# Output projection's last slab: new PSUM bank layout for its two halves and for the transposes and statistics of the final two feature tiles

A Trainium2 kernel in raw Bass, reviewed for correctness before it was run.

## The reference

~~~python
import math
import jax, jax.numpy as jnp
from jax import lax
import numpy as np
D_MODEL = 1024
BATCH = 1
SEQ = 512
DEPTH = 1
N_META = 16
BLOCK = 128
PAD = BLOCK - N_META
HEAD_DIM = 64
N_HEADS_A = 8
N_KV_A = 2
GROUP_A = N_HEADS_A // N_KV_A
WINDOW = 128
N_HEADS_B = 8
T5_BUCKETS = 32
T5_MAX_DIST = 128
PEER_HEADS = 8
PEER_NKEYS = 128
PEER_EXPERTS = PEER_NKEYS * PEER_NKEYS
PEER_DQ = 256
PEER_TOPK = 16
PEER_CHUNK = 128
LN_EPS = 1e-5
NEG = -1e30
DEEPNORM_ALPHA = (2 * DEPTH) ** 0.25
DEEPNORM_BETA = (8 * DEPTH) ** -0.25
FORGET_BIAS = 3.0
W_QA = N_HEADS_A * HEAD_DIM
W_KA = N_KV_A * HEAD_DIM
W_B = N_HEADS_B * HEAD_DIM
IN_SIZES = (W_QA, W_KA, W_KA, W_B, W_B, W_B, N_HEADS_B, D_MODEL, D_MODEL)
IN_VALUE_COLS = (False, False, True, False, False, True, False, False, False)
IN_COLS = W_QA + 2 * W_KA + 3 * W_B + N_HEADS_B + 2 * D_MODEL
kernel_name = 'hybrid_swa_fox_peer_block'
def layer_norm(x, g, b):
    xf = x.astype(jnp.float32)
    mu = jnp.mean(xf, axis=-1, keepdims=True)
    xc = xf - mu
    var = jnp.mean(xc * xc, axis=-1, keepdims=True)
    y = xc * lax.rsqrt(var + LN_EPS) * g.astype(jnp.float32) + b.astype(jnp.float32)
    return y.astype(x.dtype)
def t5_bucket(n):
    max_exact = T5_BUCKETS // 2
    nf = jnp.maximum(n, 1).astype(jnp.float32)
    large = max_exact + (jnp.log(nf / max_exact) / math.log(T5_MAX_DIST / max_exact)
                         * (T5_BUCKETS - max_exact)).astype(jnp.int32)
    large = jnp.minimum(large, T5_BUCKETS - 1)
    return jnp.where(n < max_exact, n, large)
def sliding_window_attention(q, k, v, sinks, rel_table):
    B, P = q.shape[0], q.shape[1]
    nb = P // BLOCK
    qb = q.reshape(B, nb, BLOCK, N_KV_A, GROUP_A, HEAD_DIM)
    kb = k.reshape(B, nb, BLOCK, N_KV_A, HEAD_DIM)
    vb = v.reshape(B, nb, BLOCK, N_KV_A, HEAD_DIM)
    def with_prev(t):
        prev = jnp.pad(t, ((0, 0), (1, 0), (0, 0), (0, 0), (0, 0)))[:, :-1]
        return jnp.concatenate([prev, t], axis=2)
    kk, vv = with_prev(kb), with_prev(vb)
    s = jnp.einsum('bnqhgd,bnkhd->bnhgqk', qb, kk).astype(jnp.float32) * (HEAD_DIM ** -0.5)
    qi = jnp.arange(BLOCK)[:, None] + BLOCK
    kj = jnp.arange(2 * BLOCK)[None, :]
    dist = qi - kj
    bias = rel_table[t5_bucket(jnp.maximum(dist, 0))]
    bias = bias.reshape(BLOCK, 2 * BLOCK, N_KV_A, GROUP_A).transpose(2, 3, 0, 1).astype(jnp.float32)
    kabs = jnp.arange(nb)[:, None] * BLOCK - BLOCK + kj
    valid = (dist >= 0) & (dist < WINDOW) & (kabs[:, None, :] >= PAD)
    s = jnp.where(valid[None, :, None, None], s + bias, NEG)
    sink = jnp.broadcast_to(
        sinks.reshape(N_KV_A, GROUP_A)[None, None, :, :, None, None].astype(jnp.float32),
        s.shape[:-1] + (1,))
    p = jax.nn.softmax(jnp.concatenate([s, sink], axis=-1), axis=-1)[..., :-1]
    o = jnp.einsum('bnhgqk,bnkhd->bnqhgd', p.astype(v.dtype), vv)
    return o.reshape(B, P, N_HEADS_A * HEAD_DIM)
def forgetting_attention(q, k, v, log_f):
    B, P = q.shape[0], q.shape[1]
    nb = P // BLOCK
    c = jnp.cumsum(log_f, axis=1).transpose(0, 2, 1)
    outs = []
    for n in range(nb):
        q0, q1 = n * BLOCK, (n + 1) * BLOCK
        s = jnp.einsum('bqhd,bkhd->bhqk', q[:, q0:q1], k[:, :q1]).astype(jnp.float32) * (HEAD_DIM ** -0.5)
        s = s + (c[:, :, q0:q1, None] - c[:, :, None, :q1])
        qidx = jnp.arange(q0, q1)[:, None]
        kidx = jnp.arange(q1)[None, :]
        valid = (kidx <= qidx) & (kidx >= PAD)
        p = jax.nn.softmax(jnp.where(valid, s, NEG), axis=-1)
        outs.append(jnp.einsum('bhqk,bkhd->bqhd', p.astype(v.dtype), v[:, :q1]))
    return jnp.concatenate(outs, axis=1).reshape(B, P, N_HEADS_B * HEAD_DIM)
def mixer_sublayer(h, w_in, b_in, sinks, rel_table, w_pa, w_pb, w_o):
    B, L, _ = h.shape
    z = h @ w_in + b_in
    offs = np.cumsum(IN_SIZES)[:-1].tolist()
    qa, ka, va, qb, kb, vb, fb, ga, gb = jnp.split(z, offs, axis=-1)
    def heads(t, n_heads):
        t = jnp.pad(t, ((0, 0), (PAD, 0), (0, 0)))
        return t.reshape(B, PAD + L, n_heads, HEAD_DIM)
    log_f = jnp.pad(jax.nn.log_sigmoid(fb.astype(jnp.float32)), ((0, 0), (PAD, 0), (0, 0)))
    oa = sliding_window_attention(heads(qa, N_HEADS_A), heads(ka, N_KV_A), heads(va, N_KV_A),
                                  sinks, rel_table)[:, PAD:]
    ob = forgetting_attention(heads(qb, N_HEADS_B), heads(kb, N_HEADS_B), heads(vb, N_HEADS_B),
                              log_f)[:, PAD:]
    merged = jax.nn.sigmoid(ga) * (oa @ w_pa) + jax.nn.sigmoid(gb) * (ob @ w_pb)
    return merged @ w_o
def peer_ffn(h, w_q, sub_keys, u, v):
    B, L, D = h.shape
    T = B * L
    n_chunks = -(-T // PEER_CHUNK)
    xt = jnp.pad(h.reshape(T, D), ((0, n_chunks * PEER_CHUNK - T), (0, 0))).reshape(n_chunks, PEER_CHUNK, D)
    K = PEER_TOPK
    def chunk(xc):
        q = (xc @ w_q).reshape(PEER_CHUNK, PEER_HEADS, 2, PEER_DQ // 2)
        sc = jnp.einsum('chpd,hpkd->chpk', q, sub_keys).astype(jnp.float32)
        top_s, top_i = lax.top_k(sc, K)
        cand = top_s[:, :, 0, :, None] + top_s[:, :, 1, None, :]
        best_s, best_flat = lax.top_k(cand.reshape(PEER_CHUNK, PEER_HEADS, K * K), K)
        ia = jnp.take_along_axis(top_i[:, :, 0], best_flat // K, axis=-1)
        ib = jnp.take_along_axis(top_i[:, :, 1], best_flat % K, axis=-1)
        expert = ia * PEER_NKEYS + ib
        g = jax.nn.softmax(best_s, axis=-1).astype(xc.dtype)
        u_sel = u[expert]
        v_sel = v[expert]
        a = jax.nn.gelu(jnp.einsum('cd,chkd->chk', xc, u_sel), approximate=False) * g
        return jnp.einsum('chk,chkd->cd', a, v_sel)
    out = lax.map(chunk, xt)
    return out.reshape(n_chunks * PEER_CHUNK, D)[:T].reshape(B, L, D)
def setup_inputs(seed: int = 0) -> dict:
    key = jax.random.key(seed)
    ks = jax.random.split(key, 24)
    f32 = jnp.float32
    D = D_MODEL
    beta = DEEPNORM_BETA
    nrm = lambda k, shape, s: jax.random.normal(k, shape, f32) * s
    x = nrm(ks[0], (BATCH, SEQ, D), 1.0)
    meta_tokens = nrm(ks[1], (N_META, D), 1.0)
    emb_ln_g = 1.0 + nrm(ks[2], (D,), 0.02)
    emb_ln_b = nrm(ks[3], (D,), 0.02)
    rel_bias = nrm(ks[4], (T5_BUCKETS, N_HEADS_A), 0.5)
    in_keys = jax.random.split(ks[5], len(IN_SIZES))
    w_in = jnp.concatenate(
        [nrm(kk, (DEPTH, D, n), D ** -0.5 * (beta if isv else 1.0))
         for kk, n, isv in zip(in_keys, IN_SIZES, IN_VALUE_COLS)], axis=-1)
    b_in = nrm(ks[6], (DEPTH, IN_COLS), 0.02)
    f0 = W_QA + 2 * W_KA + 3 * W_B
    b_in = b_in.at[:, f0:f0 + N_HEADS_B].add(FORGET_BIAS)
    attn_sinks = nrm(ks[7], (DEPTH, N_HEADS_A), 0.5)
    w_pa = nrm(ks[8], (DEPTH, W_QA, D), W_QA ** -0.5 * beta)
    w_pb = nrm(ks[9], (DEPTH, W_B, D), W_B ** -0.5 * beta)
    w_o = nrm(ks[10], (DEPTH, D, D), D ** -0.5 * beta)
    ln1_g = 1.0 + nrm(ks[11], (DEPTH, D), 0.02)
    ln1_b = nrm(ks[12], (DEPTH, D), 0.02)
    peer_wq = nrm(ks[13], (DEPTH, D, PEER_HEADS * PEER_DQ), D ** -0.5)
    peer_subkeys = nrm(ks[14], (DEPTH, PEER_HEADS, 2, PEER_NKEYS, PEER_DQ // 2), (PEER_DQ // 2) ** -0.5)
    peer_u = nrm(ks[15], (DEPTH, PEER_EXPERTS, D), D ** -0.5 * beta)
    peer_v = nrm(ks[16], (DEPTH, PEER_EXPERTS, D), beta)
    ln2_g = 1.0 + nrm(ks[17], (DEPTH, D), 0.02)
    ln2_b = nrm(ks[18], (DEPTH, D), 0.02)
    return {'x': x, 'meta_tokens': meta_tokens, 'emb_ln_g': emb_ln_g, 'emb_ln_b': emb_ln_b,
            'rel_bias': rel_bias, 'w_in': w_in, 'b_in': b_in, 'attn_sinks': attn_sinks,
            'w_pa': w_pa, 'w_pb': w_pb, 'w_o': w_o, 'ln1_g': ln1_g, 'ln1_b': ln1_b,
            'peer_wq': peer_wq, 'peer_subkeys': peer_subkeys, 'peer_u': peer_u, 'peer_v': peer_v,
            'ln2_g': ln2_g, 'ln2_b': ln2_b}
def reference(x, meta_tokens, emb_ln_g, emb_ln_b, rel_bias, w_in, b_in, attn_sinks, w_pa, w_pb, w_o,
              ln1_g, ln1_b, peer_wq, peer_subkeys, peer_u, peer_v, ln2_g, ln2_b):
    B = x.shape[0]
    meta = jnp.broadcast_to(meta_tokens[None].astype(x.dtype), (B, N_META, D_MODEL))
    h = layer_norm(jnp.concatenate([meta, x], axis=1), emb_ln_g, emb_ln_b)
    for l in range(DEPTH):
        y = mixer_sublayer(h, w_in[l], b_in[l], attn_sinks[l], rel_bias, w_pa[l], w_pb[l], w_o[l])
        h = layer_norm(DEEPNORM_ALPHA * h + y, ln1_g[l], ln1_b[l])
        y = peer_ffn(h, peer_wq[l], peer_subkeys[l], peer_u[l], peer_v[l])
        h = layer_norm(DEEPNORM_ALPHA * h + y, ln2_g[l], ln2_b[l])
    return h[:, N_META:]
_drawn_inputs = setup_inputs
def setup_inputs(seed=0):
    import zlib
    import numpy as np
    out = dict(_drawn_inputs(seed))
    spreads = {}
    factors = {'meta_tokens': 21.143,
     'rel_bias': 3.852,
     'attn_sinks': 64.0,
     'ln2_g': 8.243,
     'ln2_b': 8.334}
    for name, (base, spread) in spreads.items():
        noise = np.random.default_rng([zlib.crc32(name.encode()), seed]).standard_normal(out[name].shape)
        drawn = base * np.exp(spread * noise) if base else spread * noise
        out[name] = __import__('jax').numpy.asarray(drawn.astype(out[name].dtype))
    for name, factor in factors.items():
        out[name] = (out[name] * factor).astype(out[name].dtype)
    return out
~~~

## The kernel before

This version failed with a data race:

~~~text
PsumBankConflict: PSUM bank conflict (core 0): DVE READ(psS) and the earlier PE WRITE(psS) both use PSUM bank 2, partitions 0-31, and nothing orders them: the earlier instruction is PE instruction #2011 and engine DVE is only synchronized with PE instructions through #1990. Two engines may not access one 2048-byte PSUM bank within the same 32-partition quadrant at the same time, reads included and whether or not their bytes overlap (here partitions 0-127 on PE and 0-127 on DVE): the bank is one single-ported RAM per partition and the hardware does not arbitrate. On trn2 the NEFF runs to completion and NRT reports TRAINIUM_NC_ERROR_TYPE_PSUM_COLLISION (NRT_EXEC_COMPLETED_WITH_ERR, code 1004), a colliding read can return corrupted data and a colliding Activation or DVE write is mostly dropped; measured for every pairing of a PE write, an Activation read or write and a DVE read or write in one block, clean across quadrants and across banks. Order the two with a semaphore wait, or put them on different banks. (neuron-cc's scheduler fences such pairs, in a pass concourse does not run; Tile serializes the accesses to each PSUM bank.)
Prior Instruction I-13233 :  PE Matmult out=[dt.float32@psS_set+1280:[[2048, 128], [1, 256]]] in=[dt.float32r@m_hi_set+2816:[[4096, 128], [1, 256]], dt.float32r@lo_set+1664:[[4096, 128], [1, 128]]] start_tensor_calc=False stop_tensor_calc=False tile_size=(128, 128) tile_position=(0, 0) 
[cut]
~~~

Parts that the change does not touch are left out, as marked.

~~~python
from contextlib import ExitStack
import numpy as np
import concourse.bass as bass
from concourse import mybir
P = 128
D = 1024
SEQ = 512
META = 16
COLS = SEQ + META
HALF = COLS // 2
KT = D // P
NBLK = SEQ // P
HEADS = 8
HD = 64
NKEYS = 128
TOPK = 16
BUCKETS = 32
EPS = 1e-5
ALPHA = 2.0 ** 0.25
NEG = -1e30
LOWEST = -3.0e38
GATE_SCALE = 2.0 ** 15
RING = 4
N_PROJ = 18
B_GATE = N_PROJ + 1
QUAD = 32
N_EARLY = 3
N_MERGE = 24
N_OUT = 8
N_PQ = 16
FIRST_MERGE = N_PROJ
N_GATE = 2 * KT - 1
SIDE_GATES = N_GATE - 2
FIRST_MIX = FIRST_MERGE + 2 * KT
FIRST_OUT = FIRST_MERGE + N_MERGE
FIRST_PQ = FIRST_OUT + N_OUT
FIRST_U = FIRST_PQ + N_PQ
FIRST_V = FIRST_U + NKEYS
UNITS = 2 * NBLK * HEADS
EXTRA = 16
PARTS = P // EXTRA
DENSE = SEQ - P - EXTRA
LAST = FIRST_V + NKEYS
PADDED = 64
CHUNK = 8
BATCHES = DENSE // CHUNK
STORED = 16
STORES = DENSE // STORED
STORE_PARTS = 4
VGROUP = 8
GATE_PARTS = 4
HALF_SEQ = 256
PART = -(-23 // GATE_PARTS)
GATHERS = 7
SLOTS = HEADS * TOPK
MORE = SLOTS // PARTS
COLUMNS = SLOTS + MORE
NEAR, FAR_COLS = 4, 4
CANDS = NEAR * TOPK + (TOPK - NEAR) * FAR_COLS
DECODE = [4, 16, 48, 84]
TURN = [None, 21, 57, 93]
BATCH_AT = [23 + 2 * b for b in range(16)] + [59 + 2 * b for b in range(16)] + [95 + b for b in range(14)]
LOW_BY_ACT = 32
GATE_AT = [at + (3 if b < LOW_BY_ACT else 2) for b, at in enumerate(BATCH_AT)]
SEARCHES = sorted([(FIRST_PQ + 4 + 2 * h, FIRST_PQ + 5 + 2 * h, 0, h) for h in range(HEADS)] +
# ... lines 66 to 68 left out
UNIT_FIRST = [first for first, _, _, _ in SEARCHES]
UNIT_SECOND = [second for _, second, _, _ in SEARCHES]
DOT, AXPY = 0, 1
HALF_SLOTS = SLOTS // 2
ITEMS = ([(DOT, j) for j in range(HALF_SLOTS)] +
# ... lines 74 to 78 left out
DOTS_DONE = [max(i + 1 for i, it in enumerate(ITEMS) if it == (DOT, j)) for j in range(COLUMNS)]
COEF = 16
FIRST_ROWS = 0
# ... lines 82 to 112 left out
AHEAD = 3
ITEMS_AT = [0]
# ... lines 115 to 120 left out
ALU = mybir.AluOpType
ACT = mybir.ActivationFunctionType
AX = mybir.AxisListType
C_ID, C_MASK, C_IOTA, C_IOTA16, C_EPS, C_ONE, C_SUM = 0, 128, 256, 384, 400, 401, 402
C_COLS = 402 + EXTRA
# ... lines 126 to 158 left out
PAIRED = UNITS // 2
STEPS = [(u, u + 1) for u in range(0, PAIRED, 2)] + [(u,) for u in range(PAIRED, UNITS)]
N_STEPS = len(STEPS)
# ... lines 162 to 167 left out
TILES = [3] * 24 + [2] * 8 + [3, 3, 3, 3, 2, 2, 1, 2] + [2, 2, 1, 0, 2, 2, 2, 2]
def tiles_before(s):
    return sum(TILES[:s])
def slab_ended(s):
    done, before = tiles_before(s + 1) // KT, tiles_before(s) // KT
    return done - 1 if 0 <= s < N_STEPS and done > before else None
def paired_step(s):
    return s >= NBLK
def meta_slot(s, i):
    return (s // 2 % 2, s % 2) if paired_step(s) else (s % 2, i)
def block_ended(s):
    return STEPS[s][-1] // HEADS if 0 <= s < N_STEPS and STEPS[s][-1] % HEADS == HEADS - 1 else None
def build(nc, x, meta, consts, buckets, outside, norm_cols, b_cols, rel_bias, sinks, w_forget, w_proj, w_merge, w_out,
          w_pq, subkeys, u_exp, v_exp, u_rows, norm_rows, out):
    ctx = ExitStack()
    with ctx:
        def sem(name):
            return ctx.enter_context(nc.semaphore(name))
        def place(stack, **specs):
            return [stack.enter_context(nc.sbuf_tensor(n, s, t)) for n, (s, t) in specs.items()]
# ... lines 188 to 201 left out
        with ExitStack() as s:
            late_gates, = place(s, late_gates=([P, N_GATE - N_GATE // 2, SEQ], F32))
        acc, = place(ctx, acc=([P, KT, SEQ], F32))
        with ExitStack() as s:
            xin, xT = place(s, xin=([P, 5, D], F32), xT=([P, 2, COLS], F32))
            stats, mv, rs, meta_sum = place(s, stats=([P, 5, 12], F32), mv=([P, 5, 2], F32), rs=([P, 5, 5], F32),
                                  meta_sum=([META, 3], F32))
        with ExitStack() as s:
            vT, logf = place(s, vT=([P, 5, COLS], F32), logf=([HEADS, 6, COLS], F32))
        with ExitStack() as s:
            oT_hi, oT_lo = place(s, oT_hi=([P, 2, 4, SEQ], F32R), oT_lo=([P, 2, 4, SEQ], F32R))
            with ExitStack() as t:
                kaT, qbT, kbT = place(t, kaT=([P, COLS], F32), qbT=([P, 4, SEQ], F32), kbT=([P, 4, COLS], F32))
                vN, vM = place(t, vN=([P, NBLK, 640], F32), vM=([META, 640], F32))
                ckB, cq = place(t, ckB=([P, HEADS, COLS], F32), cq=([P, NBLK, HEADS], F32))
                pexp, pT, pM = place(t, pexp=([P, 2, COLS], F32), pT=([P, 3, SEQ], F32), pM=([META, 2, 2, P], F32))
                nmax, rsum, sexp, snk = place(t, nmax=([P, UNITS], F32), rsum=([P, 2, UNITS], F32),
                                              sexp=([P, UNITS], F32), snk=([P, 2, HEADS], F32))
                with ExitStack() as v:
                    relb, buck, wrow = place(v, relb=([BUCKETS, HEADS], F32), buck=([BUCKETS, 3 * P], F32),
                                             wrow=([HEADS, 2, 3 * P], F32))
                early_gates, = place(t, early_gates=([P, N_GATE // 2, SEQ], F32))
            gate, mix = place(s, gate=([P, 2, 2, SEQ], F32), mix=([P, 2, 2, SEQ], F32))
            m_hi, m_lo = place(s, m_hi=([P, KT, SEQ], F32R), m_lo=([P, KT, SEQ], F32R))
            r_tok, = place(s, r_tok=([P, NBLK, D], F32))
        with ExitStack() as s:
            stats1, mv1, rs1 = place(s, stats1=([P, NBLK, 30], F32), mv1=([P, NBLK, 2], F32), rs1=([P, 5, NBLK], F32))
        with ExitStack() as s:
            h_row, y_row = place(s, h_row=([P, D], F32), y_row=([P, D], F32))
            y_more, = place(s, y_more=([P, D], F32))
            dots, coef, idx, g_row = place(s, dots=([P, COLUMNS], F32), coef=([P, COLUMNS], F32),
                                           idx=([P, COLUMNS], U32), g_row=([P, COLUMNS], F32))
            idx_last, = place(s, idx_last=([P, SLOTS], U32))
            keys, best, gsum = place(s, keys=([P, 2, SLOTS], F32), best=([P, 2, SLOTS], F32), gsum=([P, 3, HEADS], F32))
            iabT, gT_hi, gT_lo, iota_h = place(s, iabT=([P, P // CHUNK, 2, CHUNK], F16), gT_hi=([P, P], F16),
                                                   gT_lo=([P, P], F32), iota_h=([P, NKEYS, 2], F16))
            stats2, mv2, rs2 = place(s, stats2=([P, NBLK, 12], F32), mv2=([P, NBLK, 2], F32), rs2=([P, 5, NBLK], F32))
            with ExitStack() as t:
                now, rest, cand, topv = place(t, now=([P, 2, 2, NKEYS], F32), rest=([P, 2 * NKEYS], F32),
                                              cand=([P, CANDS], F32), topv=([P, 2, TOPK], F32))
                topi, flat, pos = place(t, topi=([P, 2, 2, SLOTS], U32), flat=([P, 2, SLOTS], U32), pos=([P, 4, SLOTS], U32))
                posh, far, toph, iota_t = place(t, posh=([P, 4, SLOTS], F16), far=([P, SLOTS], F16), toph=([P, 2, SLOTS, 2], F16),
                                           iota_t=([P, TOPK, TOPK], F16))
            with ExitStack() as t:
                gel_in, = place(t, gel_in=([P, RING, DENSE], F32))
            place(s, top_space=([P, 2904], F32))
            gelu, = place(s, gelu=([P, RING, DENSE], F32))
            with ExitStack() as t:
# ... lines 250 to 254 left out
                hotAB, hotG_hi, hotG_lo = place(
                    t, hotAB=([P, 2, CHUNK, NKEYS, 2], F16),
                    hotG_hi=([P, 2, CHUNK // 2, NKEYS, 2], F16), hotG_lo=([P, 2, CHUNK // 2, NKEYS, 2], F16))
                gates, = place(t, gates=([P, 2, NKEYS, STORED], F32))
            with ExitStack() as t:
                act_t, act_hi, act_lo = place(t, act_t=([P, RING, DENSE], F32), act_hi=([P, RING, DENSE], F32R),
                                              act_lo=([P, RING, DENSE], F32R))
                gate_even, _, gate_odd = place(t, gate_even=([P, STORES, VGROUP * STORED], F32),
                                               gate_pad=([P, PADDED], F32),
                                               gate_odd=([P, STORES, VGROUP * STORED], F32))
                gate_in = (gate_even, gate_odd)
        h_more = acc[:, :, 0:P]
        eq = y_more[:, :].bitcast(F16).rearrange("p (h j i) -> p h j i", h=HEADS, i=TOPK)
        psS = ctx.enter_context(nc.psum_tensor("psS", [P, 2, 2 * SEQ], F32))
        psT = ctx.enter_context(nc.psum_tensor("psT", [P, 2 * SEQ], F32))
        psO = ctx.enter_context(nc.psum_tensor("psO", [P, 2, SEQ], F32))
        banks = [psS[:, 0, 0:SEQ], psS[:, 0, SEQ:], psS[:, 1, 0:SEQ], psS[:, 1, SEQ:],
                 psT[:, 0:SEQ], psT[:, SEQ:], psO[:, 0, :], psO[:, 1, :]]
        def out_bank(m):
            return (m + 4) % KT
        def sum_cols(k, t, count=1):
            if k >= KT - 2:
                return banks[0 if k == KT - 2 else 2][:, t * P:(t + 1) * P]
            at = (t % 2 * 2 + k % 2) * P
            return banks[((4, 5), (6, 7), (1, 3))[k // 2][t // 2]][:, at:at + count * P]
        def unit_bank(k):
            return banks[(4, 5, 7)[k % 3]]
        wide = [psS[:, 0, :], psS[:, 1, :], psT[:, :], psO[:, :, :].rearrange("p o q -> p (o q)")]
        w_dram = nc.dram_tensor("w_dram", [P, HEADS, 3 * P], F32).ap()
        c_dram = nc.dram_tensor("c_dram", [HEADS, COLS], F32).ap()
        sc_dram = nc.dram_tensor("sc_dram", [NBLK, P, 2 * HEADS * NKEYS], F32).ap()
        gelu_dram = nc.dram_tensor("gelu_dram", [NKEYS, P, DENSE], F32).ap()
        gates_dram = nc.dram_tensor("gates_dram", [NKEYS // VGROUP, P, STORES, VGROUP * STORED], F32).ap()
        idx_dram = nc.dram_tensor("idx_dram", [EXTRA, SLOTS], U32).ap()
        g_dram = nc.dram_tensor("g_dram", [EXTRA, SLOTS], F32).ap()
        v_rows = v_exp.rearrange("b a d -> (b a) d")
        cst_in, bias_in, x_in, keys_in = sem("cst_in"), sem("bias_in"), [sem(f"x_in{t}") for t in range(5)], sem("keys_in")
        landed = [sem(f"landed{r}") for r in range(RING)]
        hi_done, lo_done, slab_used = sem("hi_done"), sem("lo_done"), sem("slab_used")
        w_f_in, forget_mm = sem("w_f_in"), sem("forget_mm")
        mv_set, meta_done, rs_ready, norm_act = sem("mv_set"), sem("meta_done"), sem("rs_ready"), sem("norm_act")
        std_done, norm_done, turned, xT_done, hT_hi_done, hT_lo_done = (
            sem("std_done"), sem("norm_done"), sem("turned"), sem("xT_done"), sem("hT_hi_done"), sem("hT_lo_done"))
        evacuated = sem("evacuated")
        z_done, soft_done, c_done, c_out, ck_in, c_turned = (
            sem("z_done"), sem("soft_done"), sem("c_done"), sem("c_out"), sem("ck_in"), sem("c_turned"))
# ... lines 301 to 308 left out
        out_half = sem("out_half")
        r_done, h_done = sem("r_done"), sem("h_done")
        r_turned, r_stats_done, var1_done, std1_done = sem("r_turned"), sem("r_stats_done"), sem("var1_done"), sem("std1_done")
        rs1_done, unit_dve, unit_act, unit_turned = (
            sem("rs1_done"), sem("unit_dve"), sem("unit_act"), sem("unit_turned"))
# ... lines 314 to 381 left out
        def _(sp):
# ... lines 383 to 430 left out
            for c in range(2):
                cols = slice(c * D // 2, (c + 1) * D // 2)
                sp.wait_ge(tok_done, NBLK + c)
                sp.dma_start(out[(NBLK - 1) * P:, cols], tok[:, NBLK - 1, cols]).then_inc(out_sent, 16)
            sp.wait_ge(out_sent, 16 * (NBLK + 1))
        @block.gpsimd
        def _(pool):
# ... lines 438 to 448 left out
            pool.dma_start(ckB[:, :, :].rearrange("p h c -> p (h c)"),
                           c_dram.rearrange("h c -> (h c)").partition_broadcast(P)).then_inc(ck_in, 16)
            pool.wait_ge(r_done, N_OUT + 1)
            pool.dma_start(sk_raw[:, :, :], subkeys).then_inc(keys_in, 16)
            for q in range(N_PQ):
# ... lines 454 to 474 left out
        def _(act):
# ... lines 476 to 513 left out
            for b in range(NBLK + 1):
                act.wait_ge(v_turned, b + 1)
                if b < NBLK:
                    nc.scalar.activation(vN[:, b, :], psS[:, b % 2, 0:640], ACT.Copy).then_inc(v_ready, 1)
                else:
                    nc.scalar.activation(vM[:, :], psT[0:META, 0:640], ACT.Copy).then_inc(v_ready, 1)
# ... lines 520 to 524 left out
            for s in range(N_STEPS + 4):
# ... lines 526 to 540 left out
                if 1 <= s <= N_STEPS:
# ... lines 542 to 544 left out
                    cols = P * sum(b is not None for _, _, _, b in pieces_at(s - 1))
                    nc.scalar.activation(pT[:, (s - 1) % 3, 0:cols], psT[:, 0:cols], ACT.Copy).then_inc(pT_done, 1)
                    if has_meta(s - 1):
                        metas = has_meta(s - 1)
# ... lines 549 to 564 left out
            for m in range(KT):
# ... lines 566 to 575 left out
                act.wait_ge(mix_done, m + 1)
                nc.scalar.activation(m_hi[:, m, :], mix[:, m % 2, 0, :], ACT.Copy).then_inc(m_hi_done, 1)
            for m in range(N_OUT):
                split_hi(act, FIRST_OUT + m + AHEAD)
            act.wait_ge(var1_done, 1)
            nc.scalar.activation(rs1[:, 0, :], mv1[:, :, 1], ACT.Sqrt, bias=eps).then_inc(std1_done, 1)
            act.wait_ge(rs1_done, 1)
            for k in (0, 4):
                for t in (2, 3):
                    nc.scalar.activation(r_tok[:, t, k * P:(k + 2) * P], sum_cols(k, t, 2), ACT.Identity,
                                         scale=rs1[:, 3, t:t + 1], bias=rs1[:, 4, t:t + 1]).then_inc(unit_act, 1)
            for k in range(KT):
                if k == 4:
# ... lines 589 to 597 left out
            for q in range(N_PQ + 1):
# ... lines 599 to 606 left out
                if q >= 1:
                    act.wait_ge(sc_mm, q)
                    if q >= 3:
                        act.wait_ge(sc_out[(q - 1) % 2], 16 * ((q - 1) // 2))
                    nc.scalar.activation(sc[:, (q - 1) % 2, :], banks[4 + (q - 1) % 4], ACT.Copy).then_inc(sc_done, 1)
            def gate_exp(t):
                act.wait_ge(less_done, t + 1)
                nc.scalar.activation(best[:, t % 2, :], best[:, t % 2, :], ACT.Exp).then_inc(g_exp_done, 1)
            def rows_of_first_block():
                act.wait_ge(row_turned, 1)
                nc.scalar.activation(h_row[:, :], wide[2], ACT.Copy)
                nc.scalar.activation(h_more, wide[3].rearrange("p (k d) -> p k d", k=KT), ACT.Copy)
                nc.scalar.activation(y_row[:, :], wide[2], ACT.Copy, scale=ALPHA).then_inc(row_done, 1)
            def evacuate_batch(b):
                act.wait_ge(G_mm, b + 1)
# ... lines 622 to 653 left out
            def gelu_of_dots(c):
                act.wait_ge(item_done, DOTS_DONE[COEF * (c + 1) - 1])
                cols = slice(COEF * c, COEF * (c + 1))
                nc.scalar.activation(coef[:, cols], dots[:, cols], ACT.Gelu).then_inc(coef_done, 1)
            def norm_of_row_std(cols):
                nc.scalar.activation(rs2[:, 0, cols], mv2[:, cols, 1], ACT.Sqrt, bias=eps).then_inc(std2_done, 1)
            split_hi(act, FIRST_U + AHEAD)
            act.wait_ge(h_done, KT)
# ... lines 662 to 665 left out
            for s in range(2 * NKEYS):
# ... lines 667 to 673 left out
                if s < NKEYS:
                    act.wait_ge(slab_used, FIRST_U + s + 1)
                    if s >= RING:
                        act.wait_ge(gelu_out[s % RING], 16 * (s // RING))
                    nc.scalar.activation(gelu[:, s % RING, :], banks[s % RING][:, 0:DENSE], ACT.Gelu).then_inc(gelu_done, 1)
                if s + RING < 2 * NKEYS:
                    split_hi(act, FIRST_U + s + RING)
# ... lines 681 to 687 left out
                if s in TURN:
                    act.wait_ge(idx_turned, TURN.index(s))
                    nc.scalar.activation(gT_hi[:, :], banks[5][:, 0:P], ACT.Copy, scale=GATE_SCALE).then_inc(gT_hi_done, 1)
                for _ in range(1 if evacuated_batches <= LOW_BY_ACT else 2):
                    if (stored_parts // STORE_PARTS + 1) * (STORED // CHUNK) <= evacuated_batches and s < NKEYS:
# ... lines 693 to 711 left out
        def _(dve):
            own = Chain(dve, dve_step)
            V = nc.vector
# ... lines 715 to 800 left out
            for s in range(N_STEPS + 5):
# ... lines 802 to 813 left out
                if s < N_STEPS:
                    u, count = STEPS[s][0], len(STEPS[s])
                    window, n, h, tile, half = unit_of(u)
                    L = width_of(u)
                    S = psS[:, s % 2, 0:count * L].rearrange("p (g k) -> p g k", g=count)
                    dve.wait_ge(s_mm, s + 1)
                    if window:
                        own.mark(V.tensor_tensor(S, S, biasA[:, h:h + count, 2 * P - L:2 * P], ALU.add))
                        sum_done()
                        own.settle()
                        own.mark(V.tensor_reduce(nmax[:, u:u + count], S, AX.X, ALU.max, negate=True))
                        invert_sum()
                        own.settle()
                        V.tensor_tensor(nmax[:, u:u + count], nmax[:, u:u + count], snk[:, 1, h:h + count],
                                        ALU.min).then_inc(nmax_done, 1)
                    else:
                        for g in range(count):
                            own.mark(V.scalar_tensor_tensor(S[:, g], S[:, g], cq[:, n, h + g:h + g + 1],
                                                            ckB[:, h + g, 0:L], ALU.add, ALU.subtract))
                        sum_done()
                        own.settle()
                        own.mark(V.tensor_tensor(S[:, :, L - P:L], S[:, :, L - P:L],
                                                 mask.unsqueeze(1).to_broadcast([P, count, P]), ALU.add))
                        invert_sum()
                        own.settle()
                        V.tensor_reduce(nmax[:, u:u + count], S, AX.X, ALU.max, negate=True).then_inc(nmax_done, 1)
                else:
                    sum_done()
# ... lines 842 to 853 left out
                if w is not None:
                    dve.wait_ge(o_hi_done, w + 1)
                    cols = slice((w % NBLK) * P, (w % NBLK + 1) * P)
                    V.tensor_tensor(oT_lo[:, w // NBLK, :, cols], psO[:, w % 2, :].rearrange("p (t q) -> p t q", t=4),
                                    oT_hi[:, w // NBLK, :, cols].bitcast(F32), ALU.subtract).then_inc(o_lo_done, 1)
            split_lo(dve, FIRST_MERGE + N_GATE + AHEAD)
            for m in range(KT):
                split_lo(dve, FIRST_MIX + m + AHEAD)
                dve.wait_ge(slab_used, FIRST_MIX + m + 1)
                dve.wait_ge(gate_done, 2 * m + 2)
                if m >= 2:
                    dve.wait_ge(m_hi_done, m - 1)
                for j in range(2):
                    own.mark(V.tensor_tensor(mix[:, m % 2, j, :], banks[4 + 2 * (m % 2) + j], gate[:, m % 2, j, :], ALU.mult))
                own.settle()
                V.tensor_tensor(mix[:, m % 2, 0, :], mix[:, m % 2, 0, :], mix[:, m % 2, 1, :], ALU.add).then_inc(mix_done, 1)
                dve.wait_ge(m_hi_done, m + 1)
                V.tensor_tensor(m_lo[:, m, :], mix[:, m % 2, 0, :], m_hi[:, m, :].bitcast(F32),
                                ALU.subtract).then_inc(m_lo_done, 1)
            def quarter_stats(c):
                dve.wait_ge(r_turned, c + 1)
                for t in range(NBLK):
                    ins = V.bn_stats(stats1[:, t, 6 * c:6 * c + 6], sum_cols(2 * c, t, 2) if c < 3 else
                                     sum_cols(KT - 5 + c, t))
                    if t < NBLK - 1:
                        own.mark(ins)
                ins.then_inc(r_stats_done, 1)
            def last_stats(tiles):
                for t in tiles:
                    own.mark(V.bn_stats(stats1[:, t, 24:30], sum_cols(KT - 1, t)))
                own.settle()
                for t in tiles:
                    own.mark(V.bn_aggr(mv1[:, t, :], stats1[:, t, :]))
            for m in range(KT):
                split_lo(dve, FIRST_OUT + m + AHEAD)
                own.link(V.tensor_tensor(acc[:, m, :], hT_hi[:, m, 0:SEQ].bitcast(F32), hT_lo[:, m, 0:SEQ].bitcast(F32),
                                         ALU.add))
                if m >= 3 and m % 2 == 1:
                    quarter_stats((m - 3) // 2)
                if m == KT - 1:
                    break
                dve.wait_ge(slab_used, FIRST_OUT + m + 1)
                V.scalar_tensor_tensor(acc[:, m, :], acc[:, m, :], ALPHA, psS[:, m % 2, 0:SEQ],
                                       ALU.mult, ALU.add).then_inc(r_done, 1)
            dve.wait_ge(out_half, 1)
            V.scalar_tensor_tensor(acc[:, KT - 1, 0:HALF_SEQ], acc[:, KT - 1, 0:HALF_SEQ], ALPHA, psS[:, 1, 0:HALF_SEQ],
                                   ALU.mult, ALU.add).then_inc(r_done, 1)
            quarter_stats(3)
            dve.wait_ge(r_stats_done, 4)
            dve.wait_ge(r_turned, 5)
            last_stats((0, 1))
            dve.wait_ge(slab_used, FIRST_OUT + KT)
            V.scalar_tensor_tensor(acc[:, KT - 1, HALF_SEQ:], acc[:, KT - 1, HALF_SEQ:], ALPHA, psS[:, 1, HALF_SEQ:SEQ],
                                   ALU.mult, ALU.add).then_inc(r_done, 1)
            dve.wait_ge(r_turned, 6)
            last_stats((2, 3))
            own.settle()
            V.tensor_copy(rs1[:, 1, :], mv1[:, :, 1]).then_inc(var1_done, 1)
            dve.wait_ge(var1_done, 1)
            dve.wait_ge(std1_done, 1)
            own.link(V.reciprocal(rs1[:, 3, :], rs1[:, 0, :]))
            newton(rs1[:, 3, :], rs1[:, 1, :], rs1[:, 2, :])
            V.scalar_tensor_tensor(rs1[:, 4, :], mv1[:, :, 0], -1.0, rs1[:, 3, :], ALU.mult, ALU.mult).then_inc(rs1_done, 1)
            def unit_piece(k, t, count):
                V.tensor_scalar(r_tok[:, t, k * P:(k + count) * P], sum_cols(k, t, count), mv1[:, t, 0:1],
                                rs1[:, 3, t:t + 1], ALU.subtract, ALU.mult).then_inc(unit_dve, 1)
            for k, some in ((0, (0, 1)), (2, (0, 1, 2, 3)), (4, (0, 1))):
                for t in some:
                    unit_piece(k, t, 2)
            for k in range(KT):
                dve.wait_ge(h_done, k + 1)
                V.tensor_tensor(hT_lo[:, k, 0:SEQ], acc[:, k, :], hT_hi[:, k, 0:SEQ].bitcast(F32),
                                ALU.subtract).then_inc(hT_lo_done, 1)
                if k == 5:
                    split_lo(dve, FIRST_PQ + AHEAD)
                if k in (1, 2):
# ... lines 930 to 933 left out
            def top_first(k):
                _, _, t, h = SEARCHES[k]
                r = k % 2
                cols = slice(h * TOPK, (h + 1) * TOPK)
                first, second = slice(h * TOPK, h * TOPK + 8), slice(h * TOPK + 8, (h + 1) * TOPK)
                dve.wait_ge(now_in[r], 16 * (k // 2 + 1))
# ... lines 940 to 1113 left out
            for s in range(2 * NKEYS):
# ... lines 1115 to 1117 left out
                if 0 <= v + AHEAD < NKEYS:
# ... lines 1119 to 1130 left out
                    V.tensor_tensor(act_t[:, w % RING, :].rearrange("p (q t) -> p q t", t=STORED),
                                    gel_in[:, w % RING, :].rearrange("p (q t) -> p q t", t=STORED),
                                    gate_in[g % 2][:, :, at:at + STORED], ALU.mult).then_inc(act_done, 1)
                if 0 <= v + 2 < NKEYS:
                    w = v + 2
# ... lines 1136 to 1159 left out
            def row_moments(t):
                own.mark(V.bn_aggr(mv2[:, t, :], stats2[:, t, :]))
            def row_var(cols):
                own.settle()
                V.tensor_copy(rs2[:, 1, cols], mv2[:, cols, 1]).then_inc(var2_done, 1)
            def row_gain(t, source):
                own.mark(V.scalar_tensor_tensor(tok[:, t, :], source, mv2[:, t, 0:1], gain_shift[:, 0, :],
                                                ALU.subtract, ALU.mult))
            def row_rs(cols, count):
                dve.wait_ge(var2_done, count)
                dve.wait_ge(std2_done, count)
                own.link(V.reciprocal(rs2[:, 3, cols], rs2[:, 0, cols]))
                newton(rs2[:, 3, cols], rs2[:, 1, cols], rs2[:, 2, cols])
            def row_shift(t, cols=slice(0, D)):
                V.scalar_tensor_tensor(tok[:, t, cols], tok[:, t, cols], rs2[:, 3, t:t + 1], gain_shift[:, 1, cols],
                                       ALU.mult, ALU.add).then_inc(tok_done, 1)
# ... lines 1176 to 1213 left out
        def _(pe):
            mm, turn = nc.tensor.matmul, nc.tensor.transpose
            def slab(n, slot, out_ap, x_h, x_l, ks, ends=(True, True)):
                for a, (k, kx) in enumerate(ks):
                    wh, wl = slab_parts(slot, k)
# ... lines 1219 to 1320 left out
            def values_of(parts):
                pieces = pieces_of(parts[0][0])
                for a, (_, _, b) in enumerate(pieces):
                    ends = dict(start=a == 0, stop=a == len(pieces) - 1)
                    for u, s, first, at_meta in parts:
# ... lines 1326 to 1337 left out
                        else:
                            at = first + P * sum(c is not None for _, _, c in pieces[:a])
                            last = mm(dst, vN[:, b, f:f + HD], pT[:, s % 3, at:at + P], **ends)
                        if a == len(pieces) - 1 and u == STEPS[s][-1]:
                            last.then_inc(pv_mm, 1)
            for s in range(-1, N_STEPS + 2):
                r = s + 1
                if r < N_STEPS:
# ... lines 1346 to 1349 left out
                    for u, first in placed(r):
                        window, n, h, tile, half = unit_of(u)
                        rows = slice(HD * half, HD * half + HD)
                        if width_of(u) > SEQ:
                            pe.wait_ge(gate_in_done, SIDE_GATES - r % 2)
                        q = (qaT if window else qbT)[rows, tile, n * P:(n + 1) * P]
                        for c, k0, k1 in key_runs(u):
                            k = kaT[rows, k0:k1] if window else kbT[rows, tile, k0:k1]
                            last = mm(psS[:, r % 2, first + c:first + c + k1 - k0], q, k, start=True, stop=True)
                    last.then_inc(s_mm, 1)
                for done in range(tiles_before(max(s, 0)), tiles_before(s + 1)):
                    gate_tile(done)
                if 1 <= s <= N_STEPS:
# ... lines 1363 to 1365 left out
                    if s >= 2:
                        pe.wait_ge(pT_done, s - 1)
                        pe.wait_ge(pM_done, max(1, meta_count(s - 2)))
                    at = at_meta = 0
                    for _, c, width, b in pieces_at(s - 1):
                        src = pexp[:, (s - 1) % 2, c:c + width]
# ... lines 1372 to 1374 left out
                        else:
                            last = turn(psT[:, at:at + P], src, ident)
                            at += P
                    last.then_inc(p_turned, 1)
                if s == N_STEPS:
                    n = FIRST_MERGE + N_GATE
                    pe.wait_ge(lo_done, n + 1)
                    slab(n, n % RING, psS[:, 1, SEQ:], tokens, tokens_lo, all_k[:2], ends=(True, False))
                if s >= 2:
                    pe.wait_ge(pT_done, s - 1)
# ... lines 1385 to 1388 left out
                    elif s % 2 == 1:
                        for first, second in zip(value_places(s - 3), value_places(s - 2)):
                            values_of([first, second])
            n = FIRST_MERGE + N_GATE
            slab(n, n % RING, psS[:, 1, SEQ:], tokens, tokens_lo, all_k[2:], ends=(False, True)).then_inc(slab_used, 1)
            pe.wait_ge(o_lo_done, 2 * NBLK)
            for m in range(KT):
                n = FIRST_MIX + m
                pe.wait_ge(lo_done, n + 1)
                if m == 1:
                    pe.wait_ge(gate_in_done, N_GATE)
                if m >= 2:
                    pe.wait_ge(mix_done, m - 1)
                for e in range(2):
                    last = slab(n, n % RING, banks[4 + 2 * (m % 2) + e], lambda k: oT_hi[:, e, k, :],
                                lambda k: oT_lo[:, e, k, :], [(4 * e + k, k) for k in range(4)])
                last.then_inc(slab_used, 1)
            def turn_sum(k, tiles=range(NBLK), more=0):
                pe.wait_ge(r_done, k + 1 + more)
                for t in tiles:
                    last = turn(sum_cols(k, t), acc[:, k, t * P:(t + 1) * P], ident)
                if k % 2 == 1 or k == KT - 2:
                    last.then_inc(r_turned, 1)
            pe.wait_ge(gate_done, 2 * KT)
            for m in range(N_OUT - 1):
                n = FIRST_OUT + m
                pe.wait_ge(lo_done, n + 1)
                if m >= 2:
                    pe.wait_ge(r_done, m - 1)
                for k in range(KT):
                    if m == 0:
                        pe.wait_ge(m_lo_done, k + 1)
                    last = slab(n, n % RING, psS[:, m % 2, 0:SEQ], lambda k: m_hi[:, k, :], lambda k: m_lo[:, k, :],
                                [(k, k)], ends=(k == 0, k == KT - 1))
                last.then_inc(slab_used, 1)
                if m >= 1:
                    turn_sum(m - 1)
            n = FIRST_OUT + KT - 1
            pe.wait_ge(lo_done, n + 1)
            pe.wait_ge(r_done, KT - 2)
            for half in range(2):
                cols = slice(half * HALF_SEQ, (half + 1) * HALF_SEQ)
                for k in range(KT):
                    if half == 1 and k == 2:
                        turn_sum(KT - 2)
                    if half == 1 and k == KT - 2:
                        turn_sum(KT - 1, (0, 1))
                    last = slab(n, n % RING, psS[:, 1, cols], lambda k: m_hi[:, k, cols], lambda k: m_lo[:, k, cols],
                                [(k, k)], ends=(k == 0, k == KT - 1))
                last.then_inc(slab_used if half else out_half, 1)
            turn_sum(KT - 1, (2, 3), 1)
            def turn_unit(k):
                pe.wait_ge(unit_dve, (2, 2, 6, 6, 8, 8, 12, 16)[k])
                pe.wait_ge(unit_act, 4 if k >= 4 else 2)
                if k >= 3:
                    pe.wait_ge(h_done, k - 2)
                for t in range(NBLK):
                    last = turn(unit_bank(k)[:, t * P:(t + 1) * P], r_tok[:, t, k * P:(k + 1) * P], ident)
                last.then_inc(unit_turned, 1)
            for k in range(3):
                turn_unit(k)
            pe.wait_ge(unit_dve, 8)
            pe.wait_ge(unit_act, 4)
            for q in range(3):
                pe.wait_ge(lo_done, FIRST_PQ + q + 1)
            for k in range(KT):
                pe.wait_ge(hT_lo_done, KT + k + 1)
                for q in range(3):
                    n = FIRST_PQ + q
                    last = slab(n, n % RING, pq_bank(q), tokens, tokens_lo, [(k, k)], ends=(k == 0, k == KT - 1))
                    if k == KT - 1:
                        last.then_inc(slab_used, 1)
                if k + 3 < KT:
                    turn_unit(k + 3)
            for q in range(3, N_PQ + 1):
                if q < N_PQ:
                    n = FIRST_PQ + q
                    pe.wait_ge(lo_done, n + 1)
                    if q >= 4:
                        pe.wait_ge(pq_lo_done, q - 1 if q >= 6 else q - 3)
                    slab(n, n % RING, pq_bank(q), tokens, tokens_lo, all_k).then_inc(slab_used, 1)
                for c in ((0, 1) if q == 3 else (2, 3) if q == 4 else (q - 1,)):
                    pe.wait_ge(sk_done, 1)
# ... lines 1472 to 1474 left out
                    for t in range(NBLK):
                        toks = slice(t * P, (t + 1) * P)
                        last = split_product(banks[4 + c % 4][:, toks], pq_hi[:, c % 2, toks], pq_lo[:, c % 2, toks],
                                             sk_hi[:, c, :], sk_lo[:, c, :], True, True)
                    last.then_inc(sc_mm, 1)
# ... lines 1480 to 1483 left out
            def gate_matrices(b):
# ... lines 1485 to 1489 left out
                for c in range(CHUNK):
                    dst = banks[4 + 2 * r + c // 4][:, (c % 4) * P:(c % 4 + 1) * P]
                    q, s = c // 2, c % 2
                    mm(dst, hotAB[:, r, q, :, s], hotG_hi[:, r, q, :, s], start=True, stop=False)
                    last = mm(dst, hotAB[:, r, q, :, s], hotG_lo[:, r, q, :, s], start=False, stop=True)
                last.then_inc(G_mm, 1)
            def turn_keys(t):
                pe.wait_ge(g_done, t)
                pe.wait_ge(row_done, 1)
                if t > 1:
                    pe.wait_ge(G_act, (t - 1) * (P // CHUNK))
                turn(banks[4][:, 0:P], keys[:, 0, :], ident)
                turn(banks[4][:, P:2 * P], keys[:, 1, :], ident)
                turn(banks[5][:, 0:P], best[:, t % 2, :], ident).then_inc(idx_turned, 1)
            batch = 0
            for s in range(NKEYS):
# ... lines 1506 to 1585 left out
def kernel(x, meta_tokens, emb_ln_g, emb_ln_b, rel_bias, w_in, b_in, attn_sinks, w_pa, w_pb, w_o,
# ... lines 1587 to 1625 left out
    for name, v in ins.items():
        v = np.ascontiguousarray(v)
        arrays[f"in_{name}"] = v
        args.append(nc.dram_tensor(f"in_{name}", v.shape, mybir.dt.from_np(v.dtype), kind="ExternalInput").ap())
    out = nc.dram_tensor("out_0", (SEQ, D), F32, kind="ExternalOutput").ap()
# ... lines 1631 to 1634 left out
~~~

## The change

The last output-projection slab is computed in two 256-token halves so that DVE can evacuate the first half while PE computes the second. The change gives each half its own bank, bank 2 and then bank 0. The transposed sums of feature tiles 6 and 7 now share banks by token pair (tokens 0-1 in bank 2, tokens 2-3 in bank 0), like the other feature pairs. One `bn_stats` over 256 columns then replaces two over 128, and `stats1` shrinks to four groups.

~~~diff
--- before.py
+++ after.py
@@ -224,9 +224,9 @@
             gate, mix = place(s, gate=([P, 2, 2, SEQ], F32), mix=([P, 2, 2, SEQ], F32))
             m_hi, m_lo = place(s, m_hi=([P, KT, SEQ], F32R), m_lo=([P, KT, SEQ], F32R))
             r_tok, = place(s, r_tok=([P, NBLK, D], F32))
         with ExitStack() as s:
-            stats1, mv1, rs1 = place(s, stats1=([P, NBLK, 30], F32), mv1=([P, NBLK, 2], F32), rs1=([P, 5, NBLK], F32))
+            stats1, mv1, rs1 = place(s, stats1=([P, NBLK, 24], F32), mv1=([P, NBLK, 2], F32), rs1=([P, 5, NBLK], F32))
         with ExitStack() as s:
             h_row, y_row = place(s, h_row=([P, D], F32), y_row=([P, D], F32))
             y_more, = place(s, y_more=([P, D], F32))
             dots, coef, idx, g_row = place(s, dots=([P, COLUMNS], F32), coef=([P, COLUMNS], F32),
@@ -272,12 +272,10 @@
                  psT[:, 0:SEQ], psT[:, SEQ:], psO[:, 0, :], psO[:, 1, :]]
         def out_bank(m):
             return (m + 4) % KT
         def sum_cols(k, t, count=1):
-            if k >= KT - 2:
-                return banks[0 if k == KT - 2 else 2][:, t * P:(t + 1) * P]
             at = (t % 2 * 2 + k % 2) * P
-            return banks[((4, 5), (6, 7), (1, 3))[k // 2][t // 2]][:, at:at + count * P]
+            return banks[((4, 5), (6, 7), (1, 3), (2, 0))[k // 2][t // 2]][:, at:at + count * P]
         def unit_bank(k):
             return banks[(4, 5, 7)[k % 3]]
         wide = [psS[:, 0, :], psS[:, 1, :], psT[:, :], psO[:, :, :].rearrange("p o q -> p (o q)")]
         w_dram = nc.dram_tensor("w_dram", [P, HEADS, 3 * P], F32).ap()
@@ -879,9 +877,9 @@
                         own.mark(ins)
                 ins.then_inc(r_stats_done, 1)
             def last_stats(tiles):
                 for t in tiles:
-                    own.mark(V.bn_stats(stats1[:, t, 24:30], sum_cols(KT - 1, t)))
+                    own.mark(V.bn_stats(stats1[:, t, 18:24], sum_cols(KT - 2, t, 2)))
                 own.settle()
                 for t in tiles:
                     own.mark(V.bn_aggr(mv1[:, t, :], stats1[:, t, :]))
             for m in range(KT):
@@ -895,18 +893,17 @@
                 dve.wait_ge(slab_used, FIRST_OUT + m + 1)
                 V.scalar_tensor_tensor(acc[:, m, :], acc[:, m, :], ALPHA, psS[:, m % 2, 0:SEQ],
                                        ALU.mult, ALU.add).then_inc(r_done, 1)
             dve.wait_ge(out_half, 1)
-            V.scalar_tensor_tensor(acc[:, KT - 1, 0:HALF_SEQ], acc[:, KT - 1, 0:HALF_SEQ], ALPHA, psS[:, 1, 0:HALF_SEQ],
+            V.scalar_tensor_tensor(acc[:, KT - 1, 0:HALF_SEQ], acc[:, KT - 1, 0:HALF_SEQ], ALPHA, banks[2][:, 0:HALF_SEQ],
                                    ALU.mult, ALU.add).then_inc(r_done, 1)
-            quarter_stats(3)
-            dve.wait_ge(r_stats_done, 4)
-            dve.wait_ge(r_turned, 5)
+            dve.wait_ge(r_stats_done, 3)
+            dve.wait_ge(r_turned, 4)
             last_stats((0, 1))
             dve.wait_ge(slab_used, FIRST_OUT + KT)
-            V.scalar_tensor_tensor(acc[:, KT - 1, HALF_SEQ:], acc[:, KT - 1, HALF_SEQ:], ALPHA, psS[:, 1, HALF_SEQ:SEQ],
+            V.scalar_tensor_tensor(acc[:, KT - 1, HALF_SEQ:], acc[:, KT - 1, HALF_SEQ:], ALPHA, banks[0][:, 0:HALF_SEQ],
                                    ALU.mult, ALU.add).then_inc(r_done, 1)
-            dve.wait_ge(r_turned, 6)
+            dve.wait_ge(r_turned, 5)
             last_stats((2, 3))
             own.settle()
             V.tensor_copy(rs1[:, 1, :], mv1[:, :, 1]).then_inc(var1_done, 1)
             dve.wait_ge(var1_done, 1)
@@ -1406,9 +1403,9 @@
             def turn_sum(k, tiles=range(NBLK), more=0):
                 pe.wait_ge(r_done, k + 1 + more)
                 for t in tiles:
                     last = turn(sum_cols(k, t), acc[:, k, t * P:(t + 1) * P], ident)
-                if k % 2 == 1 or k == KT - 2:
+                if k % 2 == 1:
                     last.then_inc(r_turned, 1)
             pe.wait_ge(gate_done, 2 * KT)
             for m in range(N_OUT - 1):
                 n = FIRST_OUT + m
@@ -1428,15 +1425,16 @@
             pe.wait_ge(r_done, KT - 2)
             for half in range(2):
                 cols = slice(half * HALF_SEQ, (half + 1) * HALF_SEQ)
                 for k in range(KT):
-                    if half == 1 and k == 2:
-                        turn_sum(KT - 2)
-                    if half == 1 and k == KT - 2:
+                    if half == 1 and k == KT // 2:
+                        turn_sum(KT - 2, (0, 1))
                         turn_sum(KT - 1, (0, 1))
-                    last = slab(n, n % RING, psS[:, 1, cols], lambda k: m_hi[:, k, cols], lambda k: m_lo[:, k, cols],
+                    last = slab(n, n % RING, banks[0 if half else 2][:, 0:HALF_SEQ], lambda k: m_hi[:, k, cols], lambda k: m_lo[:, k, cols],
                                 [(k, k)], ends=(k == 0, k == KT - 1))
                 last.then_inc(slab_used if half else out_half, 1)
+            pe.wait_ge(r_done, KT + 1)
+            turn_sum(KT - 2, (2, 3))
             turn_sum(KT - 1, (2, 3), 1)
             def turn_unit(k):
                 pe.wait_ge(unit_dve, (2, 2, 6, 6, 8, 8, 12, 16)[k])
                 pe.wait_ge(unit_act, 4 if k >= 4 else 2)
~~~

## The check

The check is the build for the chip, then a run in the instruction-level simulator with its race detector on. The run must end, and the outputs must be finite and agree with the reference within bounds. The ways it can end:

A. it passes
B. a data race: two accesses to the same memory (SBUF, PSUM or DRAM) that nothing orders, a PSUM bank conflict among them
C. a semaphore race: a wait that different increments can meet, or an increment or clear that is not ordered with a wait and can change what the wait sees
D. deadlock or hang: instructions wait on each other for ever, whether the build finds the cycle, the simulator stops, or the run times out
E. NaN or inf turns up in an output or on the way
F. wrong values: finite, but they differ from the reference by more than the check allows
G. a read of memory that was never written or still holds another tile's data, or an access out of bounds
H. the build refuses the kernel: no space, an operand or instruction that the hardware rules do not allow, or a check of the builder such as low-precision accumulation
I. the chip stops the program with an error

## The review, before the run

**Banks.** `psS[:, 0, 0:SEQ]` is bank 0 and `psS[:, 1, 0:SEQ]` is bank 2. Slabs m = 0..6 alternate between them, so m = 5 uses bank 2 and m = 6 uses bank 0. For slab 7, half 0 goes to bank 2 and half 1 to bank 0. Transposes of k = 6, 7 go to bank 2 for tokens 0, 1 and bank 0 for tokens 2, 3.

**The reported conflict.** DVE reads `banks[2][:, 0:HALF_SEQ]` while PE writes half 1 to bank 0. That pair is now separate.

**Bank 0, half 1 against the evacuation of m = 6 (least trusted).** DVE reads `psS[:, m % 2, 0:SEQ]` for m = 6 after `slab_used >= FIRST_OUT + 7`, and that instruction raises `r_done` to 7.
- The last `r_done` wait on PE before the halves is `pe.wait_ge(r_done, KT - 2)`, which is 6. It covers only the evacuation of m = 5, which frees bank 2 for half 0.
- Half 1 then starts at k = 0 with `start=True` into `banks[0][:, 0:HALF_SEQ]`. No further wait appears before k = 4, where `turn_sum(KT - 2, (0, 1))` asks for 7.
- So the products of k = 0..3 are written into bank 0 with nothing ordering them after DVE's read of that bank.
- The `lo_done` wait for slab `FIRST_OUT + 7` does not help: that split is issued in DVE's m = 4 trip. `out_half` runs from PE to DVE.
- In the old code half 1 stayed in bank 2, so against the evacuations of earlier slabs waiting for 6 was enough.
- Half 0 takes long enough that DVE may well be done in time, but elapsed time is not synchronisation. The earlier message shows that the detector compares synchronised instruction numbers.

**Bank 2, transposes against the evacuation of half 0.** `turn_sum(KT - 2, (0, 1))` waits for `r_done >= 7` and writes bank 2 at columns 0:128 and 256:384. DVE's read of half 0 from bank 2, columns 0:256, raises `r_done` to 8. The transpose can therefore overwrite product columns 0:128 before DVE adds them. Only the next call, `turn_sum(KT - 1, (0, 1))`, waits for 8. Previously k = 6 turned into bank 0, for which 7 was the right value. This is a second unordered pair with overlapping bytes.

The PSUM page of the Trainium skill states that two engines on one bank and quadrant collide whether or not their bytes overlap. Both pairs qualify, over all 128 partitions.

**Checked and found safe.**
- Second token pair: `pe.wait_ge(r_done, KT + 1)` is 9, raised after DVE reads half 1 from bank 0, so the transposes of tokens 2, 3 are ordered.
- `r_turned`: odd k gives 1, 2, 3 for k = 1, 3, 5, then 4 and 5 from the two k = 7 calls. DVE waits for 4 and 5.
- `r_stats_done`: `quarter_stats` runs for c = 0, 1, 2, and the wait is now 3.
- No cycle: DVE needs only `out_half` to reach `r_done` 8, and PE signals it before it waits for 8.
- `last_stats((0, 1))` reads bank 2 after `r_turned` 4, while PE is on bank 0.
- Layout: `at = (t % 2 * 2 + k % 2) * P` puts k = 6 and 7 side by side, so `sum_cols(KT - 2, t, 2)` is a contiguous 256 columns.
- `stats1` has 24 columns, four equal groups of 256 values, all written before `bn_aggr`.
- Accumulation groups: half 0 is closed in bank 2 before transposes enter it. Half 1's open group has bank 0 to itself until its end.
- Later unit pieces of k = 6, 7 use the same two banks as before, and the `unit_dve` counts are unchanged.
- Shapes, dtypes and space show no new problem.

A: 3%, B: 93%, C: 1%, D: 1%, E: 0%, F: 1%, G: 0%, H: 1%, I: 0%.

Forecast: B.

## The result

The version failed with a data race.

~~~text
PsumBankConflict: PSUM bank conflict (core 0): PE WRITE(psS) and the earlier DVE READ(psS) both use PSUM bank 0, partitions 0-31, and nothing orders them: the earlier instruction is DVE instruction #457 and engine PE is only synchronized with DVE instructions through #454. Two engines may not access one 2048-byte PSUM bank within the same 32-partition quadrant at the same time, reads included and whether or not their bytes overlap (here partitions 0-127 on DVE and 0-127 on PE): the bank is one single-ported RAM per partition and the hardware does not arbitrate. On trn2 the NEFF runs to completion and NRT reports TRAINIUM_NC_ERROR_TYPE_PSUM_COLLISION (NRT_EXEC_COMPLETED_WITH_ERR, code 1004), a colliding read can return corrupted data and a colliding Activation or DVE write is mostly dropped; measured for every pairing of a PE write, an Activation read or write and a DVE read or write in one block, clean across quadrants and across banks. Order the two with a semaphore wait, or put them on different banks. (neuron-cc's scheduler fences such pairs, in a pass concourse does not run; Tile serializes the accesses to each PSUM bank.)
Prior Instruction I-6654 : DVE TensorScalarPtr wait:S[slab_used]>=49 out=[dt.float32@acc_set+3072:[[4096, 128], [1, 512]]] in=[dt.float32@acc_set+3072:[[4096, 128], [1, 512]], 1.189207115002721, dt.float32@psS_set:[[2048, 128], [1, 512]]] op0=AluOpType.mult reverse0=False op1=AluOpType.add reverse1=False apply_transpose=False is_tensor_scalar_addr=False is_scalar_tensor_tensor=True is_tensor_tensor_scan=False negate_second_output=False  update:S[r_done]++1
Current Instruction I-13207 :  PE Matmult out=[dt.float32@psS_set:[[2048, 128], [1, 256]]] in=[dt.float32r@m_lo_set+256:[[4096, 128], [1, 256]], dt.float32r@hi_set+1024:[[4096, 128], [1, 128]]] start_tensor_calc=True stop_tensor_calc=False tile_size=(128, 128) tile_position=(0, 0) 
~~~

## The repair

A later version passed the same check. Against the failing version:

~~~diff
--- before.py
+++ after.py
@@ -1419,20 +1419,23 @@
                                 [(k, k)], ends=(k == 0, k == KT - 1))
                 last.then_inc(slab_used, 1)
                 if m >= 1:
                     turn_sum(m - 1)
             n = FIRST_OUT + KT - 1
             pe.wait_ge(lo_done, n + 1)
             pe.wait_ge(r_done, KT - 2)
             for half in range(2):
                 cols = slice(half * HALF_SEQ, (half + 1) * HALF_SEQ)
+                if half == 1:
+                    pe.wait_ge(r_done, KT - 1)
                 for k in range(KT):
                     if half == 1 and k == KT // 2:
+                        pe.wait_ge(r_done, KT)
                         turn_sum(KT - 2, (0, 1))
                         turn_sum(KT - 1, (0, 1))
                     last = slab(n, n % RING, banks[0 if half else 2][:, 0:HALF_SEQ], lambda k: m_hi[:, k, cols], lambda k: m_lo[:, k, cols],
                                 [(k, k)], ends=(k == 0, k == KT - 1))
                 last.then_inc(slab_used if half else out_half, 1)
             pe.wait_ge(r_done, KT + 1)
             turn_sum(KT - 2, (2, 3))
             turn_sum(KT - 1, (2, 3), 1)
             def turn_unit(k):
~~~

## Why

**The fault.** Slab 7 of the output projection was split over two banks, and the wait before the two halves was left as it stood for the old layout. `last = slab(n, n % RING, banks[0 if half else 2][:, 0:HALF_SEQ], ...` puts half 1 into bank 0. The last occupant of bank 0 was slab m = 6, which DVE evacuates from `psS[:, m % 2, 0:SEQ]`. Before the two halves the highest `r_done` value that PE waits for is that of `pe.wait_ge(r_done, KT - 2)`, that is 6.

**The count.** Evacuations m = 0..6 raise `r_done` to 1..7, so 6 proves that m = 5 has left bank 2 and says nothing of m = 6. That is enough for half 0 but not for half 1. PE does not ask for 7 until `turn_sum(KT - 2, (0, 1))` at k = 4 of half 1.

**The message.** The prior instruction is DVE's, with `wait:S[slab_used]>=49`. `FIRST_OUT` is 18 + 24 = 42, and 42 + 6 + 1 = 49, so this is m = 6; `acc_set+3072` is 6 × 512 and agrees. The current one is a PE matmul to `psS_set` offset 0, 256 columns, with `start_tensor_calc=True` and `m_lo_set+256`: k = 0 of half 1. PE is synchronised through DVE #454 and the read is #457. A gap of three fits m = 5's evacuation, then m = 6's split, its add and its evacuation, if `split_lo` emits one instruction; its body is left out.

**A second pair.** `turn_sum(KT - 2, (0, 1))` waits for 7 and writes bank 2, columns 0:128 and 256:384. DVE's read of half 0, bank 2 columns 0:256, raises `r_done` to 8. Nothing orders the two. The run reported only the earlier pair, so this one rests on the code alone.

**The repair.** `pe.wait_ge(r_done, KT - 1)` at the start of half 1 asks for 7. It holds half 1 until m = 6 has been read, and so removes the reported conflict. `pe.wait_ge(r_done, KT)` before the transposes asks for 8. It holds them until half 0 has been read out of bank 2, and so removes the second pair. Each wait names the increment attached to the conflicting read, so both are cures and do not merely silence the check. Neither closes a cycle: the increment to 7 needs `slab_used` from m = 6, the increment to 8 needs `r_turned` at 3 (in `quarter_stats(2)`) and `out_half`, and PE signals all three earlier in its own order. The repair changes no other line, and the version passed.

**What the change got right.** The conflict of the version before was DVE reading bank 2 while PE wrote `psS_set+1280`, half 1 in that same bank. Separate banks keep that evacuation apart from half 1's products, and the repair retains the layout.

**Not settled.** A version with only the first new wait was not run, so no tool message confirms the second pair. Nor does any run show whether values were actually damaged: the detector objects to missing order, and its message puts the read earlier.

## On a chip

It could do harm on a chip: the Trainium skill's PSUM page says that two engines on one bank and quadrant at the same time raise a collision error (status 1004) and that colliding reads mostly return wrong data. By the code, half 1 also overwrites columns 0:256 of the sums that DVE is still to read if PE gets ahead. Whether the two would overlap in time on hardware is not shown.

## The review in hindsight

The review was right and named the very pair that the tool reported. The deciding step was to ask what the remaining wait proves for the new bank: "It covers only the evacuation of m = 5, which frees bank 2 for half 0." Counting `r_done` per evacuation (7 for m = 6) and finding no wait for 7 before k = 4 settled it.

It also ruled out the indirect routes, `lo_done` (issued in DVE's m = 4 trip) and `out_half` (from PE to DVE), before calling the pair unordered. It refused to let the length of half 0 stand in for a semaphore.

The second pair it named, the transposes of k = 6 into bank 2 against the read of half 0, was not reported by the run, but the repair adds a wait for exactly that place. One line was loose: "DVE needs only `out_half` to reach `r_done` 8" leaves out the wait of `quarter_stats(2)` for `r_turned` 3. PE signals that before the halves too, so the conclusion holds.

## What to carry to other kernels

When a buffer's bank changes, recompute every wait that guards it: find the new bank's previous occupant, the increment that its last reader on each engine makes, and the wait value that covers each. A wait that was right for the old bank may be one too low for the new one. Do this for each writer that moves, transposes as well as matmuls, and do not accept a long stretch of other work between two accesses as order.
